# A change to a kernel

A Trainium2 kernel in raw Bass. Each change is traced through the code before it is run; then its result is given, and at the end why.

## The inputs

From the reference program:

~~~python
D_MODEL = 2048
BATCH = 1
SEQ = 256
DEPTH = 1
F32 = jnp.float32
CHUNK = 64
N_META = 16
N_MIXERS = 3
CONV_WIDTH = 31
MLA_HEADS = D_MODEL // 128
MLA_Q_LORA = D_MODEL // 4
MLA_KV_LORA = D_MODEL // 8
MLA_NOPE = 128
MLA_ROPE = 64
MLA_V = 128
ROPE_THETA = 10000.0
Q_BLOCK = 128
HGRN_HEAD_DIM = 128
HGRN_HEADS = D_MODEL // HGRN_HEAD_DIM
HGRN_BLOCK = 16
N_EXPERTS = 32
N_GROUPS = 4
EXPERTS_PER_GROUP = N_EXPERTS // N_GROUPS
TOP_K = 2
EXPERT_FF = D_MODEL // 4
MOE_BLOCK = 256
DEEPNORM_ALPHA = (2 * DEPTH) ** 0.25
DEEPNORM_BETA = (8 * DEPTH) ** -0.25
N_CONV_LAYERS = len(range(0, DEPTH, N_MIXERS))
N_MLA_LAYERS = len(range(1, DEPTH, N_MIXERS))
N_HGRN_LAYERS = len(range(2, DEPTH, N_MIXERS))
LN_EPS = 1e-5
RMS_EPS = 1e-6
kernel_name = 'hybrid_chunk_causal_conv_mla_hgrn2_moe'
~~~

The reference program's inputs, by name, type and shape:

~~~text
x: float32 [1, 256, 2048]
meta_tokens: float32 [16, 2048]
ln_mix_g: float32 [1, 2048]
ln_mix_b: float32 [1, 2048]
ln_ffn_g: float32 [1, 2048]
ln_ffn_b: float32 [1, 2048]
conv_pw1_w: float32 [1, 2048, 4096]
conv_pw1_b: float32 [1, 4096]
conv_dw_w: float32 [1, 31, 2048]
conv_dw_b: float32 [1, 2048]
conv_ln_g: float32 [1, 2048]
conv_ln_b: float32 [1, 2048]
conv_pw2_w: float32 [1, 2048, 2048]
conv_pw2_b: float32 [1, 2048]
mla_wdq: float32 [0, 2048, 512]
mla_q_norm_g: float32 [0, 512]
mla_wuq: float32 [0, 512, 3072]
mla_wdkv: float32 [0, 2048, 320]
mla_kv_norm_g: float32 [0, 256]
mla_wukv: float32 [0, 256, 4096]
mla_wo: float32 [0, 2048, 2048]
hgrn_w_in: float32 [0, 2048, 8192]
hgrn_lb_logits: float32 [1, 2048]
hgrn_norm_g: float32 [0, 128]
hgrn_wo: float32 [0, 2048, 2048]
router_w: float32 [2048, 32]
router_b: float32 [32]
moe_w_gate: float32 [1, 32, 2048, 512]
moe_w_up: float32 [1, 32, 2048, 512]
moe_w_down: float32 [1, 32, 512, 2048]
~~~

## The kernel

This version passes the check below. Parts that the changes do not touch are left out, as marked.

~~~python
import concourse.bass as bass
from concourse import mybir
from concourse.bass import ds
from contextlib import ExitStack
D = 2048
SEQ = 256
META = 16
LEN = META + SEQ
TAPS = 31
E = 32
GROUPS = 4
PER = E // GROUPS
FF = 512
P = 128
KT = D // P
TT = SEQ // P
SLOTS = 64
BLOCKS = SEQ // SLOTS
ALPHA = 2.0 ** 0.25
LN_EPS = 1e-5
PAD = TAPS - 1 - META
PAR = 5 + TAPS
RING = 12
RAW = 4
PARTS = 4
W1_CHUNKS = 2 * KT
W_CHUNKS = W1_CHUNKS + KT
QUAD = 4
QUADS = E // QUAD
PW2_LEAD = 2
MID_QUAD = 4
N_CONSTS = 9
BEGUN = 2
SUMMED = 4
DVE_TAPS = TAPS - BEGUN - SUMMED
WARM = 30
AFTER_LOGITS = 24
TERMS = 17
PAIR_OF = (0, 1, 2, 1)
TILE_OPS = DVE_TAPS + 3
SHIFT_TILES = 4
SHIFTED = ((0, 4),)
SQUARED = ((4, 8), (8, 12), (12, 14), (14, 15), (0, 4), (15, 16))
NORMED = ((0, 1), (1, 2), (2, 4), (4, 8), (8, 12), (12, 16))
def build(nc, xT_in, x_in, par_in, w1, w2, b2, ln1_g, ln1_b, ln2_g, ln2_b, rw_in, rb_in, wg, wu, wd, out):
    f32, bf16, u32, i32 = mybir.dt.float32, mybir.dt.bfloat16, mybir.dt.uint32, mybir.dt.int32
    f32r = mybir.dt.float32r
    ALU, ACT, AX = mybir.AluOpType, mybir.ActivationFunctionType, mybir.AxisListType
    ctx = ExitStack()
    with ctx:
        def sb(name, shape, dt=f32):
            return ctx.enter_context(nc.sbuf_tensor(name, shape, dt))
        def sem(name):
            return ctx.enter_context(nc.semaphore(name))
        def under(name, shape):
            with nc.sbuf_tensor(name, shape, f32r) as tensor:
                return tensor
        with nc.sbuf_tensor("ring_r", [P, RING, 2048], f32r) as ring_r, \
                nc.sbuf_tensor("xT_r", [P, KT, LEN], f32r) as xT_r:
# ... lines 60 to 71 left out
        gain_bias_r = under("gain_bias_r", [P, 2, D])
        b2_rows = gain_bias_r[0:2, 1, :]
        ln_parts = gain_bias_r[:, 0, 0:4 * KT].rearrange("p (w a k) -> p w a k", w=2, a=2)
        h_lo_all = sb("h_lo_all", [P, 2, D])
        gain, bias = (conv[:, 8 * a:8 * a + 8, :].rearrange("p k t -> p (k t)") for a in range(2))
        gain_cols, bias_cols = sb("gain_cols", [P, KT]), sb("bias_cols", [P, KT])
        gain_k, bias_k = sb("gain_k", [P, KT]), sb("bias_k", [P, KT])
        row_sums = sb("row_sums", [P, 2, E])
        offset = sb("offset", [P, TT, E])
        par = sb("par", [P, KT * PAR])
        glu_sig = sb("glu_sig", [P, 2, LEN])
        u = sb("u", [P, 2, PAD + LEN])
        terms_r = under("terms_r", [P, TERMS, SEQ])
        terms = sb("terms", [P, TERMS, SEQ])
        mean_sb, rstd_c, var_c, newton = (terms[:, m, :] for m in range(TERMS - 4, TERMS))
        total_c, shift = terms[:, TERMS - 6, :], terms[:, TERMS - 5, :]
        minus_half = sb("minus_half", [P, TT])
        ones = sb("ones", [P, P])
        mean_w = sb("mean_w", [P, P])
        ident = sb("ident", [P, P])
        ident_alpha = sb("ident_alpha", [P, P])
        b2_cols = sb("b2_cols", [P, KT])
        b2_parts = sb("b2_parts", [P, 2, KT], f32r)
        ones_r = sb("ones_r", [64, P], f32r)
        before = sb("before", [P, P], bf16)
        ones_b = sb("ones_b", [P, P], bf16)
        rw = sb("rw", [P, KT * E])
        logit_parts = glu_sig[:, 0, 0:SEQ]
        norm_tmp = glu_sig[:, 1, 0:TT]
        rb = sb("rb", [P, E])
        stats = sb("stats", [P, TT, 4, 6])
# ... lines 103 to 130 left out
        def by_k(t, g):
            return h[:, t, g * 1024:(g + 1) * 1024].rearrange("p (n c) -> p c n", c=8)
# ... lines 133 to 141 left out
        ps = ctx.enter_context(nc.psum_tensor("ps", [P, 8, 512], f32))
        def running(j):
            bank = 7 - j % 2
            return ps[:, bank, 0:SEQ], ps[:, bank, SEQ:2 * SEQ]
        def products_of(j):
            return terms[:, SUMMED * (j % 2):SUMMED * (j % 2) + SUMMED, :]
# ... lines 148 to 156 left out
        ps_shift, ps_mean, ps_var = ps[:, 5, 0:SEQ], ps[:, 5, 0:SEQ], ps[:, 4, 0:SEQ]
        ps_end = ps[:, 4:6, :]
        ps_gain = ps[:, 0:3, :]
        SCALED_BANK = (6, 7, 3, 4)
        ROWS_BANK = (6, 2)
        ROWS_AT = (0, 32)
# ... lines 163 to 174 left out
        w_hi = sem("w_hi")
# ... lines 176 to 178 left out
        s_hi_s, s_lo_s = sem("s_hi_s"), sem("s_lo_s")
        glu_s = sem("glu_s")
        made = sem("made")
        begun = sem("begun")
        taps = sem("taps")
        pool_terms = sem("pool_terms")
        pooled = sem("pooled")
        sums = sem("sums")
        kept = sem("kept")
        ones_r_s = sem("ones_r_s")
        b2_hi, b2_lo, b2_rows_s = sem("b2_hi"), sem("b2_lo"), sem("b2_rows_in")
        shift_ps, shifted = sem("shift_ps"), sem("shifted")
        centred = sem("centred")
        squared = sem("squared")
        var_in = sem("var_in")
        root = sem("root")
        var_ready = sem("var_ready")
        root_made = sem("root_made")
        pool_steps = sem("pool_steps")
        scaled = sem("scaled")
        silu_c = sem("silu_c")
        pw2 = sem("pw2")
        step = sem("step")
        cols_s = sem("cols_in")
        scaled_rw = sem("scaled_rw")
        rows_sum_in, sums_ps, sums_sb = sem("rows_sum_in"), sem("sums_ps"), sem("sums_sb")
        raw_0, raw_1 = sem("raw_0"), sem("raw_1")
        rows_ps = sem("rows_ps")
        ln_hi, ln_lo, ln_rows_s = sem("ln_hi"), sem("ln_lo"), sem("ln_rows_in")
        normed = sem("normed")
        hT_ps = sem("hT_ps")
# ... lines 210 to 241 left out
        def wait(eng, s, value):
            if isinstance(value, int) and value <= 0:
                return
            eng.wait_ge(s, value)
        w1_v = w1.rearrange("(p k) n -> p k n", k=KT)
        DVE_LOWS = (1,)
        def low_made(eng, n):
            if isinstance(n, int) and n <= max(DVE_LOWS):
                if n in DVE_LOWS:
                    eng.wait_ge(w_lo_dve, DVE_LOWS.index(n) + 1)
                else:
                    eng.wait_ge(w_lo, n + 1 - sum(m < n for m in DVE_LOWS))
            else:
                eng.wait_ge(w_lo, n + 1 - len(DVE_LOWS))
        def raw_slot(n):
            return n % RAW
        def hi_slot(n):
            return RAW + 2 * (n % PARTS)
        def lo_slot(n):
            return RAW + 2 * (n % PARTS) + 1
# ... lines 262 to 264 left out
        LOADS = [("gate", 0, 0), ("up", 0, 2), ("gate", 1, 4), ("up", 1, 6), ("down", 0, 8), ("down", 1, 10)]
        def landed_before(s):
            return W_CHUNKS // RAW if s < RAW else 0
        def chunk_used(eng, s, items):
            if not (isinstance(items, int) and items <= 0):
                eng.wait_ge(freed[s], items)
        def last_use(kind, s):
            return s // 4 * 4 + 3 if kind != "down" else s + 1
        def in_halves(n):
            return isinstance(n, int) and n == 1
        def normed_in(k):
            return [a <= k < b for a, b in NORMED].index(True)
        def in_advance(n):
            return isinstance(n, int) and n == 2
        def n_is_first(n):
            return isinstance(n, int) and n == 0
        UP_END, DOWN_END = 7, 11
        def expert_of(m):
            return m % E
        def block_of(m):
            return m // E
        def load_quads(eng):
            eng.wait_ge(pairs_s, 1)
            return eng.value_load(quads_i[0:1, 0:1], min_val=QUADS, max_val=BLOCKS * QUADS)
        def load_last(eng):
            return eng.value_load(quads_i[0:1, 1:2], min_val=QUADS - 1, max_val=BLOCKS * QUADS - 1)
        def load_late(eng):
            return eng.value_load(quads_i[0:1, 3:4], min_val=MID_QUAD, max_val=(BLOCKS - 1) * QUADS + MID_QUAD)
        def load_late_adds(eng):
            return eng.value_load(quads_i[0:1, 4:5], min_val=16 * MID_QUAD - 8,
                                  max_val=16 * ((BLOCKS - 1) * QUADS + MID_QUAD) - 8)
        def load_last_adds(eng):
            return eng.value_load(quads_i[0:1, 2:3], min_val=16 * (QUADS - 1) - 8, max_val=16 * (BLOCKS * QUADS - 1) - 8)
        @block.sync
        def _(sp):
            def pw1_chunks(i, xT_v=None):
                for c in range(8):
                    col = (c % 2) * D + (4 * i + c // 2) * P
                    if not (isinstance(i, int) and c < RAW):
                        low_made(sp, 8 * i + c - RAW)
                    if xT_v is not None and c < 2:
                        sp.dma_start(xT[:, 8 * c:8 * c + 8, :], xT_v[:, 8 * c:8 * c + 8, :]).then_inc(xT_in_s[c], 16)
                    sp.dma_start(ring[:, raw_slot(c), :].rearrange("p (k n) -> p k n", k=KT),
                                 w1_v[:, :, ds(col, P)]).then_inc(arrived[raw_slot(c)], 16)
                    if xT_v is not None and c == 2:
                        sp.dma_start(par[:, :], par_in).then_inc(par_s, 16)
                        sp.dma_start(b2_cols[:, :], b2.rearrange("o (p k) -> (o p) k", k=KT)).then_inc(b2_s, 16)
            def pw2_chunk(k):
                n = W1_CHUNKS + k
                low_made(sp, n - RAW)
                sp.dma_start(ring[:, raw_slot(n), :], w2[k * P:(k + 1) * P, :]).then_inc(arrived[raw_slot(n)], 16)
# ... lines 316 to 319 left out
            for dst, src in ((gain_cols, ln1_g), (bias_cols, ln1_b)):
                sp.dma_start(dst[:, :], src.rearrange("o (k p) -> p (o k)", p=P),
                             allow_slow_non_contiguous=True).then_inc(cols_s, 16)
            for dst, src in ((gain_k, ln1_g), (bias_k, ln1_b)):
                sp.dma_start(dst[:, :].rearrange("p (g c) -> p g c", g=2),
# ... lines 325 to 331 left out
            for k in range(RAW):
                pw2_chunk(k)
            sp.wait_ge(w_used, W1_CHUNKS)
            sp.dma_start(h[:, :, :], x_in.rearrange("(t p) d -> p t d", p=P)).then_inc(x_s, 16)
            for k in range(RAW, KT - 1):
# ... lines 337 to 388 left out
            def quad(i):
                for q in range(QUAD):
                    expert_chunks(QUAD * i + q, expert_of(QUAD * i + q), q)
# ... lines 392 to 413 left out
        def _(pool):
            n_marks = [0]
            def mark(ins):
                n_marks[0] += 1
                ins.then_inc(marks, 1)
                pool.wait_ge(marks, n_marks[0])
            def const(ins):
                ins.then_inc(consts, 1)
# ... lines 422 to 439 left out
            def low(n, c):
                pool.wait_ge(w_hi, n + 1)
                nc.gpsimd.tensor_tensor(ring_r[:, lo_slot(c), :], ring[:, raw_slot(c), :],
                                        ring_r[:, hi_slot(c), :].bitcast(f32), ALU.subtract).then_inc(w_lo, 1)
            def pool_sum(tile, j):
                part = products_of(j)
                last = isinstance(tile, int) and tile == KT - 1
                pool.wait_ge(pool_terms, tile + 1)
                nc.gpsimd.tensor_tensor(part[:, 0:2, :], part[:, 0:2, :], part[:, 2:4, :], ALU.add
                                        ).then_inc(pool_steps, 1)
                pool.wait_ge(pool_steps, tile + 1)
                nc.gpsimd.tensor_tensor(part[:, 0, :], part[:, 0, :], part[:, 1, :], ALU.add
                                        ).then_inc(pool_steps if last else pooled, 1)
                if last:
                    pool.wait_ge(pool_steps, KT + 1)
                    nc.gpsimd.tensor_tensor(part[:, 0, :], part[:, 0, :], shift, ALU.subtract).then_inc(pooled, 1)
            def low_pass(i, tiles=4):
                for j in range(tiles):
                    low(8 * i + 2 * j + PARTS, 2 * j % 4)
                    low(8 * i + 2 * j + 1 + PARTS, (2 * j + 1) % 4)
                    pool_sum(4 * i + j, j)
            def shift_tiles(a, b):
                pool.wait_ge(kept, b)
                pool.wait_ge(shifted, 1)
                part = conv[:, a:b, :]
                nc.gpsimd.tensor_tensor(part, part, shift.rearrange("p (o t) -> p o t", o=1)
                                        .broadcast_to([P, b - a, SEQ]), ALU.subtract).then_inc(centred, 1)
            def inverse_root(count, dst, var):
                pool.wait_ge(var_ready, count)
                nc.gpsimd.tensor_tensor(dst, var, minus_half[:, 0:dst.shape[1]], ALU.pow).then_inc(root_made, 1)
            for n in range(PARTS):
                if n not in DVE_LOWS:
                    low(n, n)
            pool.wait_ge(b2_hi, 1)
            nc.gpsimd.tensor_tensor(b2_parts[:, 1, :], b2_cols[:, :], b2_parts[:, 0, :].bitcast(f32),
                                    ALU.subtract).then_inc(b2_lo, 1)
            with pool.Fori(0, KT // 4 - 1) as i:
                low_pass(i)
            low_pass(KT // 4 - 1, tiles=3)
            for a, b in SHIFTED:
                shift_tiles(a, b)
            pool_sum(KT - 1, 3)
            for n in range(W1_CHUNKS + 2, W_CHUNKS):
                low(n, n % 4)
            for t in range(TT):
                inverse_root(1 + t, rstd[:, t:t + 1], mv[:, t, 1:2])
            pool.wait_ge(primed, 1)
            for n in range(4):
                t, g = n % 2, n // 2
                part = slice(8 * g, 8 * g + 8)
                pool.wait_ge(h_hi_s, n + 1)
                nc.gpsimd.tensor_tensor(h_lo[:, t, part, :], by_k(t, g), h_hi[:, t, part, :].bitcast(f32),
                                        ALU.subtract).then_inc(h_lo_s, 1)
            inverse_root(1 + TT, rstd[:, :], mv[:, :, 1])
            pool.wait_ge(bias2_s, 16)
            for c in range(4):
                cols = slice(c * 512, (c + 1) * 512)
                pool.wait_ge(scaled_r, c + 1)
                nc.gpsimd.tensor_tensor(result[:, 1, cols], result[:, 1, cols], bias[:, cols], ALU.add
                                        ).then_inc(out_pool, 1)
        @block.scalar
        def _(act):
            def preload(func):
                act.preload_act_table(func)
            def high(n, c):
                act.wait_ge(arrived[raw_slot(c)], 16 * (n - c) // RAW + 16 * (c // RAW) + 16)
                wait(act, w_used, n - PARTS + 1)
                nc.scalar.activation(ring_r[:, hi_slot(c), :], ring[:, raw_slot(c), :], ACT.Copy
                                     ).then_inc(w_hi, 1)
            preload(ACT.Sigmoid)
            for half in range(2):
# ... lines 511 to 516 left out
            act.wait_ge(b2_s, 16)
            nc.scalar.activation(b2_parts[:, 0, :], b2_cols[:, :], ACT.Copy).then_inc(b2_hi, 1)
            act.wait_ge(par_s, 16)
            def gates_of(i):
                for j in range(4):
# ... lines 522 to 525 left out
                    def gate():
                        act.wait_ge(w_used, 2 * tile + 2)
                        wait(act, made, tile - 1)
                        nc.scalar.activation(glu_sig[:, j % 2, :], ps[:, 2 * PAIR_OF[j] + 1, 0:LEN], ACT.Sigmoid,
                                             bias=par[:, ds(at + 1, 1)]).then_inc(glu_s, 1)
# ... lines 531 to 535 left out
                    else:
                        high(2 * tile + PARTS, 2 * j + PARTS)
                        gate()
                        if isinstance(i, int) and tile == SHIFT_TILES + 1:
                            act.wait_ge(shift_ps, 1)
                            nc.scalar.activation(shift, ps_shift, ACT.Copy, scale=KT / SHIFT_TILES).then_inc(shifted, 1)
                    if not last and not first:
                        high(2 * tile + 1 + PARTS, 2 * j + 1 + PARTS)
# ... lines 544 to 564 left out
            def keep_before(i, j):
                tile = 4 * i + j - 1
                act.wait_ge(taps, tile * TILE_OPS + TILE_OPS)
                nc.scalar.activation(conv[:, ds(tile, 1), :].rearrange("p o t -> p (o t)"),
                                     running((j + 3) % 4)[1], ACT.Copy).then_inc(kept, 1)
            gates_of(0)
            act.wait_ge(consts, N_CONSTS)
            nc.scalar.activation(ones_r[:, :], ones[0:64, :], ACT.Copy).then_inc(ones_r_s, 1)
            gates_of(1)
            with act.Fori(2, KT // 4 - 1) as i:
                gates_of(i)
            gates_of(KT // 4 - 1)
            for c, (a, b) in enumerate(SQUARED):
                if (a, b) in SHIFTED:
                    act.wait_ge(centred, SHIFTED.index((a, b)) + 1)
                else:
                    act.wait_ge(taps, (b - 1) * TILE_OPS + DVE_TAPS + (3 if b < KT else 2))
                nc.scalar.activation(squares[:, a:b, :], conv[:, a:b, :], ACT.Square).then_inc(squared, 1)
                if c == 2:
                    high(W1_CHUNKS + 3, 3)
            preload(ACT.Sqrt)
            act.wait_ge(var_in, 1)
            nc.scalar.activation(rstd_c, var_c, ACT.Sqrt).then_inc(root, 1)
            preload(ACT.Silu)
            for k in range(KT):
                if k == NORMED[-1][0]:
                    high(W1_CHUNKS + PARTS, PARTS)
                act.wait_ge(scaled, normed_in(k) + 1)
                nc.scalar.activation(conv[:, k, :], conv[:, k, :], ACT.Silu,
                                     scale=par[:, k * PAR + 3:k * PAR + 4],
                                     bias=par[:, k * PAR + 4:k * PAR + 5]).then_inc(silu_c, 1)
            act.wait_ge(cols_s, 64)
            for w, cols in enumerate((gain_k, bias_k)):
                nc.scalar.activation(ln_parts[:, w, 0, :], cols[:, :], ACT.Copy).then_inc(ln_hi, 1)
            for n in range(W1_CHUNKS + PARTS + 1, W_CHUNKS):
                high(n, n)
            preload(ACT.Sigmoid)
            for n in range(4, 4 * TT):
# ... lines 603 to 608 left out
            for n in range(4):
                t, half = n // 2, n % 2
                act.wait_ge(hT_ps, n + 1)
                nc.scalar.activation(hT[:, 8 * half:8 * half + 8, t * P:(t + 1) * P],
                                     ps[:, 4 * t + 2 * half:4 * t + 2 * half + 2, :]
                                     .rearrange("p b (k c) -> p (b k) c", c=P), ACT.Copy).then_inc(hT_sb, 1)
            act.wait_ge(logits, 1)
            nc.scalar.activation(logit_parts[:, 0:P], ps[:, 0, 0:P], ACT.Copy).then_inc(logit_sb, 1)
            def high_rows(n):
                t, g = n % 2, n // 2
                act.wait_ge(normed, t + 1)
                nc.scalar.activation(h_hi[:, t, 8 * g:8 * g + 8, :], by_k(t, g), ACT.Copy).then_inc(h_hi_s, 1)
            high_rows(0)
            act.wait_ge(logit_sum, 1)
# ... lines 623 to 627 left out
            def copy_x(i):
                chunk_used(act, UP_END, QUAD * i)
                for b in range(8):
                    act.wait_ge(x_ps, 8 * i + b + 1)
                    for k in (2 * b, 2 * b + 1):
                        ins = nc.scalar.activation(xgT[:, k, :, :].rearrange("p i s -> p (i s)"),
                                                   ps_x[:, b % 2, k % 2 * 256:(k % 2 + 1) * 256], ACT.Identity,
                                                   scale=gain_k[:, k:k + 1], bias=bias_k[:, k:k + 1])
                    ins.then_inc(x_sb, 1)
# ... lines 637 to 676 left out
            act.wait_ge(end_y[1], 3)
            nc.scalar.activation(ps_gain[:, 2, :], gain[:, 2 * 512:3 * 512], ACT.Copy).then_inc(gain_ps, 1)
            act.wait_ge(rstd_2, 1)
            for c in range(4):
                act.wait_ge(centred_g, c + 1)
                part = result[:, 1, c * 512:(c + 1) * 512]
                nc.scalar.activation(part, part, ACT.Copy, scale=rstd[:, 1:2]).then_inc(scaled_r, 1)
        @block.vector
        def _(dve):
            n_step, n_root = [0], [0]
            def done(ins):
                n_step[0] += 1
                ins.then_inc(step, 1)
                dve.wait_ge(step, n_step[0])
            def inverse_root(root, var, tmp):
                tmp = tmp[:, 0:1]
                n_root[0] += 1
                dve.wait_ge(root_made, n_root[0])
                refine(root, var, tmp)
            def refine(root, var, tmp, signal=None):
                done(nc.vector.tensor_tensor(tmp, root, root, ALU.mult))
                done(nc.vector.tensor_tensor(tmp, tmp, var, ALU.mult))
                done(nc.vector.tensor_scalar(tmp, tmp, -0.5, 1.5, ALU.mult, ALU.add))
                ins = nc.vector.tensor_tensor(root, root, tmp, ALU.mult)
                if signal is None:
                    done(ins)
                else:
                    ins.then_inc(signal, 1)
            done(nc.vector.memset(u[:, :, 0:PAD], 0.0))
            for half in range(2):
# ... lines 707 to 710 left out
                for n in DVE_LOWS if half == 1 else ():
                    dve.wait_ge(w_hi, n + 1)
                    nc.vector.tensor_tensor(ring_r[:, lo_slot(n), :], ring[:, raw_slot(n), :],
                                            ring_r[:, hi_slot(n), :].bitcast(f32), ALU.subtract).then_inc(w_lo_dve, 1)
            dve.wait_ge(par_s, 16)
            def make_u(tile):
                j = tile % 4
                dve.wait_ge(glu_s, tile + 1)
                nc.vector.scalar_tensor_tensor(
                    out=u[:, tile % 2, PAD:PAD + LEN], in0=ps[:, 2 * PAIR_OF[j], 0:LEN],
                    scalar=par[:, tile * PAR:tile * PAR + 1], in1=glu_sig[:, tile % 2, :],
                    op0=ALU.add, op1=ALU.mult).then_inc(made, 1)
            def conv_tile(tile):
                at = tile * PAR
# ... lines 725 to 728 left out
                for k in range(DVE_TAPS):
                    dst = sums_ab[k % 2]
                    if k > 1:
                        dve.wait_ge(taps, count + k - 1)
                    nc.vector.scalar_tensor_tensor(out=dst, in0=u[:, tile % 2, k:k + SEQ],
                                                   scalar=par[:, at + 5 + k:at + 6 + k], in1=dst,
                                                   op0=ALU.mult, op1=ALU.add).then_inc(taps, 1)
                if tile + 1 < KT:
                    make_u(tile + 1)
                rest = products_of(tile)[:, 0, :]
                dve.wait_ge(pooled, tile + 1)
                dve.wait_ge(taps, count + DVE_TAPS)
                nc.vector.tensor_tensor(rest, sums_ab[0], rest, ALU.add).then_inc(taps, 1)
                dve.wait_ge(taps, count + DVE_TAPS + 1)
                if tile == KT - 1:
                    nc.vector.tensor_tensor(conv[:, tile, :], sums_ab[1], rest, ALU.add).then_inc(taps, 1)
                    return
                nc.vector.tensor_tensor(sums_ab[1], sums_ab[1], rest, ALU.add).then_inc(taps, 1)
                dve.wait_ge(taps, count + DVE_TAPS + 2)
                if tile >= SHIFT_TILES:
                    dve.wait_ge(shifted, 1)
                    nc.vector.tensor_tensor(conv[:, tile, :], sums_ab[1], shift, ALU.subtract).then_inc(taps, 1)
                elif tile == 0:
                    nc.vector.tensor_copy(total_c, sums_ab[1]).then_inc(taps, 1)
                else:
                    nc.vector.tensor_tensor(total_c, sums_ab[1], total_c, ALU.add).then_inc(taps, 1)
            make_u(0)
            for tile in range(KT):
                conv_tile(tile)
            def over_tiles(row, a, b):
                return row.rearrange("p (o t) -> p o t", o=1).broadcast_to([P, b - a, SEQ])
            def centre_tiles(c):
                a, b = NORMED[c]
                dve.wait_ge(centred, len(SHIFTED))
                part = conv[:, a:b, :]
                done(nc.vector.tensor_tensor(part, part, over_tiles(mean_sb, a, b), ALU.subtract))
            def scale_tiles(c):
                a, b = NORMED[c]
                part = conv[:, a:b, :]
                nc.vector.tensor_tensor(part, part, over_tiles(rstd_c, a, b), ALU.mult).then_inc(scaled, 1)
            def split_tiles(c):
                a, b = NORMED[c]
                dve.wait_ge(silu_c, b)
                nc.vector.tensor_copy(s_hi[:, a:b, :], conv[:, a:b, :]).then_inc(s_hi_s, 1)
                dve.wait_ge(s_hi_s, c + 1)
                nc.vector.tensor_tensor(s_lo[:, a:b, :], conv[:, a:b, :], s_hi[:, a:b, :].bitcast(f32),
                                        ALU.subtract).then_inc(s_lo_s, 1)
            dve.wait_ge(sums, 1)
            done(nc.vector.tensor_copy(mean_sb, ps_mean))
            done(nc.vector.tensor_tensor(newton, ps_mean, mean_sb, ALU.mult))
            dve.wait_ge(sums, 2)
            nc.vector.scalar_tensor_tensor(out=var_c, in0=ps_var, scalar=LN_EPS, in1=newton,
                                           op0=ALU.add, op1=ALU.subtract).then_inc(var_in, 1)
            for c in range(2):
                centre_tiles(c)
            dve.wait_ge(root, 1)
            done(nc.vector.reciprocal(rstd_c, rstd_c))
            refine(rstd_c, var_c, newton)
            for c in range(2):
                scale_tiles(c)
            split_tiles(0)
            for c in range(2, len(NORMED)):
                centre_tiles(c)
                scale_tiles(c)
                split_tiles(c - 1)
            split_tiles(len(NORMED) - 1)
            dve.wait_ge(rw_s, 16)
            dve.wait_ge(cols_s, 64)
            rw_k = rw[:, :].rearrange("p (k e) -> p k e", e=E)
            for cols, dst in ((bias_cols, bias_rw.rearrange("p (k e) -> p k e", e=E)), (gain_cols, rw_k)):
                nc.vector.tensor_tensor(dst, rw_k, cols[:, :].rearrange("p (k o) -> p k o", o=1)
                                        .broadcast_to([P, KT, E]), ALU.mult).then_inc(scaled_rw, 1)
            dve.wait_ge(scaled_rw, 2)
            for a, part in enumerate((bias_rw, rw[:, :])):
# ... lines 803 to 808 left out
            def norm_stats(t):
                for c in range(4 if t == 0 else 0):
                    cols = slice(c * 512, (c + 1) * 512)
                    dve.wait_ge(pw2, c + 1)
                    nc.vector.scalar_tensor_tensor(out=h[:, 0, cols], in0=h[:, 0, cols], scalar=ALPHA, in1=ps[:, c, :],
                                                   op0=ALU.mult, op1=ALU.add).then_inc(raw_0, 1)
                for c in range(4):
                    dve.wait_ge((raw_0, raw_1)[t], c + 1)
                    ins = nc.vector.bn_stats(stats[:, t, c, :], h[:, t, c * 512:(c + 1) * 512])
                done(ins)
                done(nc.vector.bn_aggr(mv[:, t, :], stats[:, t, :, :].rearrange("p c s -> p (c s)")))
                nc.vector.tensor_scalar(mv[:, t, 1:2], mv[:, t, 1:2], LN_EPS, None, ALU.add).then_inc(var_ready, 1)
            def logit_offset(t):
                inverse_root(rstd[:, t:t + 1], mv[:, t, 1:2], norm_tmp)
                done(nc.vector.tensor_scalar(offset[:, t, :], row_sums[:, 1, :], mv[:, t, 0:1], rstd[:, t:t + 1],
                                             ALU.mult, ALU.mult))
                done(nc.vector.tensor_tensor(offset[:, t, :], row_sums[:, 0, :], offset[:, t, :], ALU.subtract))
            def normalise(t):
                dve.wait_ge(hT_ps, 2 + 2 * t)
                nc.vector.tensor_scalar(h[:, t, :], h[:, t, :], mv[:, t, 0:1], rstd[:, t:t + 1],
                                        ALU.subtract, ALU.mult).then_inc(normed, 1)
            norm_stats(0)
            dve.wait_ge(sums_ps, 1)
# ... lines 832 to 889 left out
            def pick_slots(i, rank=rank):
                wait(dve, x_ps, 8 * i)
                wait(dve, weighted, i)
                nc.vector.tensor_tensor(
                    pick[:, :, :, :],
                    slot_no[:, ds(block_of(QUAD * i), 1), :].rearrange("p (o i) s -> p o i s", o=1)
                    .broadcast_to([P, TT, QUAD, SLOTS]),
                    rank[:, :, ds(expert_of(QUAD * i), QUAD)].rearrange("p t (i o) -> p t i o", o=1)
                    .broadcast_to([P, TT, QUAD, SLOTS]), ALU.is_equal).then_inc(picked_s, 1)
# ... lines 899 to 931 left out
            def add_rows(adds, banks, skip_last=False):
                for k in banks:
                    if skip_last and k % 4 == 3:
                        continue
                    dve.wait_ge(add_ps, adds + k + 1)
                    part = h[:, k // 4, k % 4 * 512:(k % 4 + 1) * 512]
                    nc.vector.tensor_tensor(part, part, ps_add[:, k % 2, :], ALU.add).then_inc(added, 1)
            def scale_rows(half):
                dve.wait_ge(rows_ps, half + 1)
                part = h[:, :, half * 1024:(half + 1) * 1024]
                gain_1, bias_1 = (ps[:, bank:bank + 2, :].rearrange("p (o b) n -> p o (b n)", o=1)
                                  .broadcast_to([P, TT, 1024]) for bank in ROWS_BANK)
                nc.vector.scalar_tensor_tensor(out=part, in0=part, scalar=ALPHA, in1=gain_1,
                                               op0=ALU.mult, op1=ALU.mult).then_inc(total_0, 1)
                dve.wait_ge(total_0, 2 * half + 1)
                nc.vector.scalar_tensor_tensor(out=part, in0=bias_1, scalar=ALPHA, in1=part,
                                               op0=ALU.mult, op1=ALU.add).then_inc(total_0, 1)
                dve.wait_ge(total_0, 2 * half + 2)
            def quad(i, ends=False, adds=None):
# ... lines 951 to 965 left out
                for q in range(QUAD):
# ... lines 967 to 971 left out
                    up = 256 - q % 2 * 256
                    nc.vector.tensor_tensor(mid, act_sb, ps_gu[:, up:up + 256], ALU.mult).then_inc(mid_done, 1)
                    if combines:
                        add_rows((adds, 16 * i)[q // 2], range(0, 4), skip_last=ends and q == 2)
# ... lines 976 to 1006 left out
            def end_rows(c):
                dve.wait_ge(end_ps, c + 1)
                nc.vector.tensor_copy(y[SLOTS:P, c * 512 + 256:(c + 1) * 512], ps_y[SLOTS:P, c % 2, 0:256]
                                      ).then_inc(end_y[1], 1)
            def end_add(c):
                cols = slice(c * 512, (c + 1) * 512)
                for t in range(TT):
                    dve.wait_ge(add_ps, adds + 2 * c + t + 1)
                    if c < 3:
                        nc.vector.tensor_tensor(h[:, t, cols], h[:, t, cols], ps_add[:, t, :], ALU.add
                                                ).then_inc(added, 1)
                for t in range(TT):
                    if c < 3:
                        dve.wait_ge(added, adds - 2 + 2 * c + t + 1)
                    ins = nc.vector.bn_stats(stats[:, t, c, :], h[:, t, cols] if c < 3 else ps_end[:, t, :])
                return ins
# ... lines 1023 to 1034 left out
            def centre(t, c):
                cols = slice(c * 512, (c + 1) * 512)
                src, by = (h[:, t, cols], ps_gain[:, c, :]) if c < 3 else (ps_end[:, t, :], gain[:, cols])
                return nc.vector.scalar_tensor_tensor(
                    out=ps[:, SCALED_BANK[c], :] if t == 0 else result[:, 1, cols], in0=src,
                    scalar=mv[:, t, 0:1], in1=by, op0=ALU.subtract, op1=ALU.mult)
# ... lines 1041 to 1051 left out
            for c in range(5):
                if c < 4:
                    centre(0, c).then_inc(centred_0, 1)
                if c > 0:
                    cols = slice((c - 1) * 512, c * 512)
                    dve.wait_ge(centred_0, c)
                    nc.vector.scalar_tensor_tensor(out=result[:, 0, cols], in0=ps[:, SCALED_BANK[c - 1], :],
                                                   scalar=rstd[:, 0:1], in1=bias[:, cols],
                                                   op0=ALU.mult, op1=ALU.add).then_inc(out_dve, 1)
        @block.tensor
        def _(pe):
            def pw1_part(n, c, bank, part, ks):
                w_part, x_part = ((0, x_hi), (0, x_lo), (1, x_hi))[part]
                w = ring_r[:, (hi_slot(c), lo_slot(c))[w_part], :].rearrange("p (k n) -> p k n", k=KT)
                if part == 0:
                    pe.wait_ge(w_hi, n + 1)
                if part == 2:
                    low_made(pe, n)
                for k in ks:
                    mm = nc.tensor.matmul(ps[:, bank, 0:LEN], w[:, k, :], x_part[:, k, :],
                                          start=(part == 0 and k == 0), stop=(part == 2 and k == KT - 1))
                return mm
            def shift_mean():
                pe.wait_ge(consts, N_CONSTS)
                pe.wait_ge(made, 3)
                pe.wait_ge(glu_s, 3)
                pe.wait_ge(taps, SHIFT_TILES * TILE_OPS)
                nc.tensor.matmul(ps_shift, mean_w[:, :], total_c, start=True, stop=True).then_inc(shift_ps, 1)
            def pw1_pass(i, begin=0, shift_at=None):
                for c in range(begin, 8):
# ... lines 1082 to 1103 left out
            with pe.Fori(2, KT // 4) as i:
                pw1_pass(i)
            def prime_bias(bank):
                nc.tensor.matmul(ps[:, bank, :], ones_r[0:2, :], b2_rows[:, bank % 4 * 512:(bank % 4 + 1) * 512],
                                 start=True, stop=False)
            def prime_x(bank):
                return nc.tensor.matmul(ps[:, bank, :], ident_alpha[:, :],
                                        h[:, bank // 4, bank % 4 * 512:(bank % 4 + 1) * 512], start=False, stop=False)
            def squares_part(c):
                pe.wait_ge(squared, c + 1)
                for k in range(*SQUARED[c]):
                    mm = nc.tensor.matmul(ps_var, mean_w[:, :], squares[:, k, :], start=(k == SQUARED[0][0]),
                                          stop=(k == KT - 1))
                return mm
            def mean_part(k):
                pe.wait_ge(taps, k * TILE_OPS + DVE_TAPS + (3 if k < KT - 1 else 2))
                return nc.tensor.matmul(ps_mean, mean_w[:, :], conv[:, k, :], start=(k == SHIFT_TILES),
                                        stop=(k == KT - 1))
            def keep_warm(bank, count):
                slot = hi_slot(W1_CHUNKS)
                pe.wait_ge(w_hi, W1_CHUNKS + 1)
                for _ in range(count):
                    nc.tensor.matmul(ps[:, bank, :], ring_r[:, slot, 0:P], ring_r[:, slot, 0:512], start=True, stop=True)
            pe.wait_ge(consts, N_CONSTS)
            pe.wait_ge(made, KT - 1)
            pe.wait_ge(b2_rows_s, 32)
            pe.wait_ge(ones_r_s, 1)
            for bank in range(2):
                prime_bias(bank)
            for k in range(SHIFT_TILES, KT - 1):
                mean_part(k)
            pe.wait_ge(made, KT)
            for bank in range(2, 4):
                prime_bias(bank)
            for c in range(5):
                squares_part(c)
            pe.wait_ge(x_s, 16)
            keep_warm(7, 5)
            mean_part(KT - 1).then_inc(sums, 1)
            squares_part(5).then_inc(sums, 1)
            for bank in (7, 6):
                prime_bias(bank)
                prime_x(bank)
            pe.wait_ge(var_in, 1)
            keep_warm(4, 3)
            for bank in (4, 5):
                prime_bias(bank)
                mm = prime_x(bank)
            mm.then_inc(primed, 1)
            def pw2_part(t, k):
                n = W1_CHUNKS + k
                parts = ((s_hi, hi_slot(n)), (s_lo, hi_slot(n)), (s_hi, lo_slot(n)))
                order = [(part, nb) for nb in range(4) for part in range(3)] if k == KT - 1 \
                    else [(part, nb) for part in range(3) for nb in range(4)]
                for at, (part, nb) in enumerate(order):
                    if t == 0 and (part, nb) == (1, 0):
                        pe.wait_ge(s_lo_s, normed_in(k) + 1)
                    if t == 0 and (part, nb) == (2, 0):
                        low_made(pe, n)
                    s_part, slot = parts[part]
# ... lines 1164 to 1169 left out
            for step_k in range(KT + PW2_LEAD):
                if step_k < KT:
                    k = step_k
                    pe.wait_ge(s_hi_s, normed_in(k) + 1)
                    pe.wait_ge(w_hi, W1_CHUNKS + k + 1)
                    pw2_part(0, k)
                if step_k == KT:
                    pe.wait_ge(raw_0, 1)
                    pe.wait_ge(rows_sum_in, 2)
                    nc.tensor.matmul(ps_sums, ones[:, :], row_sums[:, :, :].rearrange("p a e -> p (a e)"),
                                     start=True, stop=True).then_inc(sums_ps, 1)
                if step_k >= PW2_LEAD:
                    k = step_k - PW2_LEAD
                    pw2_part(1, k).then_inc(w_used, 1)
            def keep_clock(count):
                for _ in range(count):
                    mm = nc.tensor.matmul(ps[:, 3, 0:P], ones[:, :], ones[:, :], start=True, stop=True)
                return mm
# ... lines 1188 to 1215 left out
            def gather(i, banks):
                pe.wait_ge(picked_s, i + 1)
                for b in banks:
                    wait(pe, x_sb, 8 * i + b - 1)
                    for kk in range(2):
                        for at, (part, t) in enumerate(((h_hi, 0), (h_hi, 1), (h_lo, 0), (h_lo, 1))):
                            mm = nc.tensor.matmul(ps_x[:, b % 2, kk * 256:(kk + 1) * 256],
                                                  part[:, t, 2 * b + kk, :],
                                                  pick[:, t, :, :].rearrange("p i s -> p (i s)"),
                                                  start=(at == 0), stop=(at == 3))
                    mm.then_inc(x_ps, 1)
            def rows_part(half):
                pe.wait_ge(ln_rows_s, 128)
                pe.wait_ge(pairs_s, 1)
                wait(pe, total_0, 2 * half)
                for at, bank in zip(ROWS_AT, ROWS_BANK):
                    for nb in range(2):
                        cols = slice(half * 1024 + nb * 512, half * 1024 + (nb + 1) * 512)
                        mm = nc.tensor.matmul(ps[:, bank + nb, :], ones_r[at:at + 2, :], rows_r[at:at + 2, cols],
                                              start=True, stop=True)
                mm.then_inc(rows_ps, 1)
            def landed(s, n):
                pe.wait_ge(arrived[s], 16 * (landed_before(s) + n) + 16)
            def combine(rows, pairs, adds, banks):
                pe.wait_ge(y_sb[0], rows)
                pe.wait_ge(y_sb[1], rows)
                pe.wait_ge(pT_sb, pairs)
                for k in banks:
                    t, cb = k // 4, k % 4
                    wait(pe, added, adds + max(k - 1, 0))
                    nc.tensor.matmul(ps_add[:, k % 2, :], pickT[:, t, :], y[:, cb * 512:(cb + 1) * 512],
                                     start=True, stop=True).then_inc(add_ps, 1)
            def combine_last(rows, pairs, adds, banks):
                pe.wait_ge(y_sb[0], rows)
# ... lines 1250 to 1260 left out
            def prime_end(adds):
                pe.wait_ge(added, adds)
                for t in range(TT):
                    nc.tensor.matmul(ps_end[:, t, :], ident[:, :], h[:, t, 3 * 512:4 * 512], start=True, stop=False)
# ... lines 1265 to 1280 left out
            def end_combine(c, adds):
                pe.wait_ge(end_y[0], c + 1)
                pe.wait_ge(end_y[1], c + 1)
                for t in range(TT):
                    if c < 3:
                        pe.wait_ge(added, adds + 2 * max(c - 1, 0) + (t + 1 if c else 0))
                    nc.tensor.matmul(ps_add[:, t, :] if c < 3 else ps_end[:, t, :], pickT[:, t, :],
                                     y[:, c * 512:(c + 1) * 512], start=(c < 3), stop=True).then_inc(add_ps, 1)
            def quad(i, ends=False, adds=None):
                if adds is None:
# ... lines 1291 to 1403 left out
def kernel(**inputs):
# ... lines 1405 to 1423 left out
    args = [nc.dram_tensor(n, a.shape, _mybir.dt.from_np(a.dtype), kind="ExternalInput").ap()
            for n, a in arrays.items()]
    out = nc.dram_tensor("out", (SEQ, D), _mybir.dt.float32, kind="ExternalOutput").ap()
# ... lines 1427 to 1430 left out
~~~

## The check

Each version is built for the chip and then run in the instruction-level simulator with its race detector on. The run must end, and the outputs must be finite and agree with the reference within bounds. A version can fail by a data race, a semaphore race, a deadlock, NaN or inf, wrong values, a read of memory that it has not written, or a refusal by the build. The simulator fills memory that was never written with NaN and refuses most reads of bytes that still belong to an earlier tile.

## Change 1, to the kernel above

~~~diff
--- before.py
+++ after.py
@@ -84,7 +84,7 @@
         terms_r = under("terms_r", [P, TERMS, SEQ])
         terms = sb("terms", [P, TERMS, SEQ])
         mean_sb, rstd_c, var_c, newton = (terms[:, m, :] for m in range(TERMS - 4, TERMS))
-        total_c, shift = terms[:, TERMS - 6, :], terms[:, TERMS - 5, :]
+        minus_root, total_c, shift = (terms[:, m, :] for m in range(TERMS - 7, TERMS - 4))
         minus_half = sb("minus_half", [P, TT])
         ones = sb("ones", [P, P])
         mean_w = sb("mean_w", [P, P])
@@ -191,7 +191,7 @@
         centred = sem("centred")
         squared = sem("squared")
         var_in = sem("var_in")
-        root = sem("root")
+        mean_2, root, root_2 = sem("mean_2"), sem("root"), sem("root_2")
         var_ready = sem("var_ready")
         root_made = sem("root_made")
         pool_steps = sem("pool_steps")
@@ -455,9 +455,13 @@
                     nc.gpsimd.tensor_tensor(part[:, 0, :], part[:, 0, :], shift, ALU.subtract).then_inc(pooled, 1)
             def low_pass(i, tiles=4):
                 for j in range(tiles):
+                    first = isinstance(i, int) and i + j == 0
+                    if first:
+                        pool_sum(0, 0)
                     low(8 * i + 2 * j + PARTS, 2 * j % 4)
                     low(8 * i + 2 * j + 1 + PARTS, (2 * j + 1) % 4)
-                    pool_sum(4 * i + j, j)
+                    if not first:
+                        pool_sum(4 * i + j, j)
             def shift_tiles(a, b):
                 pool.wait_ge(kept, b)
                 pool.wait_ge(shifted, 1)
@@ -473,7 +477,8 @@
             pool.wait_ge(b2_hi, 1)
             nc.gpsimd.tensor_tensor(b2_parts[:, 1, :], b2_cols[:, :], b2_parts[:, 0, :].bitcast(f32),
                                     ALU.subtract).then_inc(b2_lo, 1)
-            with pool.Fori(0, KT // 4 - 1) as i:
+            low_pass(0)
+            with pool.Fori(1, KT // 4 - 1) as i:
                 low_pass(i)
             low_pass(KT // 4 - 1, tiles=3)
             for a, b in SHIFTED:
@@ -582,9 +587,15 @@
                 nc.scalar.activation(squares[:, a:b, :], conv[:, a:b, :], ACT.Square).then_inc(squared, 1)
                 if c == 2:
                     high(W1_CHUNKS + 3, 3)
-            preload(ACT.Sqrt)
+                if c == len(SQUARED) - 2:
+                    preload(ACT.Abs_reciprocal_sqrt)
+            act.wait_ge(sums, 1)
+            nc.scalar.activation(newton, ps_mean, ACT.Square).then_inc(mean_2, 1)
             act.wait_ge(var_in, 1)
-            nc.scalar.activation(rstd_c, var_c, ACT.Sqrt).then_inc(root, 1)
+            nc.scalar.activation(rstd_c, var_c, ACT.Abs_reciprocal_sqrt).then_inc(root, 1)
+            act.wait_ge(root, 1)
+            nc.scalar.activation(newton, rstd_c, ACT.Square).then_inc(root_2, 1)
+            nc.scalar.activation(minus_root, rstd_c, ACT.Copy, scale=-0.5).then_inc(root_2, 1)
             preload(ACT.Silu)
             for k in range(KT):
                 if k == NORMED[-1][0]:
@@ -775,15 +786,17 @@
                                         ALU.subtract).then_inc(s_lo_s, 1)
             dve.wait_ge(sums, 1)
             done(nc.vector.tensor_copy(mean_sb, ps_mean))
-            done(nc.vector.tensor_tensor(newton, ps_mean, mean_sb, ALU.mult))
+            dve.wait_ge(mean_2, 1)
             dve.wait_ge(sums, 2)
             nc.vector.scalar_tensor_tensor(out=var_c, in0=ps_var, scalar=LN_EPS, in1=newton,
                                            op0=ALU.add, op1=ALU.subtract).then_inc(var_in, 1)
             for c in range(2):
                 centre_tiles(c)
-            dve.wait_ge(root, 1)
-            done(nc.vector.reciprocal(rstd_c, rstd_c))
-            refine(rstd_c, var_c, newton)
+            dve.wait_ge(root_2, 1)
+            done(nc.vector.tensor_tensor(newton, newton, var_c, ALU.mult))
+            dve.wait_ge(root_2, 2)
+            done(nc.vector.scalar_tensor_tensor(out=rstd_c, in0=newton, scalar=-3.0, in1=minus_root,
+                                                op0=ALU.add, op1=ALU.mult))
             for c in range(2):
                 scale_tiles(c)
             split_tiles(0)
@@ -1119,11 +1132,6 @@
                 pe.wait_ge(taps, k * TILE_OPS + DVE_TAPS + (3 if k < KT - 1 else 2))
                 return nc.tensor.matmul(ps_mean, mean_w[:, :], conv[:, k, :], start=(k == SHIFT_TILES),
                                         stop=(k == KT - 1))
-            def keep_warm(bank, count):
-                slot = hi_slot(W1_CHUNKS)
-                pe.wait_ge(w_hi, W1_CHUNKS + 1)
-                for _ in range(count):
-                    nc.tensor.matmul(ps[:, bank, :], ring_r[:, slot, 0:P], ring_r[:, slot, 0:512], start=True, stop=True)
             pe.wait_ge(consts, N_CONSTS)
             pe.wait_ge(made, KT - 1)
             pe.wait_ge(b2_rows_s, 32)
@@ -1138,14 +1146,13 @@
             for c in range(5):
                 squares_part(c)
             pe.wait_ge(x_s, 16)
-            keep_warm(7, 5)
+            prime_bias(7)
+            prime_x(7)
             mean_part(KT - 1).then_inc(sums, 1)
             squares_part(5).then_inc(sums, 1)
-            for bank in (7, 6):
-                prime_bias(bank)
-                prime_x(bank)
+            prime_bias(6)
+            prime_x(6)
             pe.wait_ge(var_in, 1)
-            keep_warm(4, 3)
             for bank in (4, 5):
                 prime_bias(bank)
                 mm = prime_x(bank)
~~~

### Trace

1. The hunks, in order.
 - `minus_root` becomes row 10 of `terms`; `total_c` and `shift` stay rows 11 and 12.
 - Semaphores `mean_2` and `root_2` are new.
 - `low_pass`: for tile 0, `pool_sum(0, 0)` moves ahead of `low(4, 0)` and `low(5, 1)`.
 - Pool's loop: trip 0 is unrolled, and Fori covers 1 and 2.
 - ScalarE: the table preload moves before the last square. A square of `ps_mean` (bank 5) into `newton` is added, Sqrt becomes `Abs_reciprocal_sqrt`, and two helper activations are added.
 - VectorE: the bank 5 product, the reciprocal and the four `refine` operations go; two operations replace them.
 - TensorE: `keep_warm` goes; bank 7 is primed before `mean_part(15)`, bank 6 after.

2. Rows. TERMS is 17, so `range(10, 13)` gives 10, 11, 12, and rows 13 to 16 are `mean_sb`, `rstd_c`, `var_c`, `newton`. `products_of` covers rows 0 to 3 and 4 to 7. Does row 10 collide? No printed line names it. Lines 148 to 156, which may place views of `terms_r`, are left out. No allocation grows. The names are local views with shape [128, 256], the same as `rstd_c`.

3. Pool for tile 0. The old order was low 4, low 5, sum 0; the new order is sum 0, low 4, low 5. Could the sum need something that needs low 4? It waits for `pool_terms` 1. The products need u of tile 0, hence `glu_s` 1, hence `w_used` 2, hence lows 0 and 1. Lows 0, 2 and 3 are made by Pool before `low_pass`, and low 1 by VectorE. None needs low 4.

4. ScalarE's own order matters too. `high(4)` needs chunk 4, loaded after low 0; `high(5)` needs low 1; `high(6)` and `high(7)` need lows 2 and 3. `high(8)` is the first that needs low 4, and it belongs to tile 2. A cycle exists only if tile 0's products are issued after `high(8)`. The issuing lines, in the unprinted part of `gates_of`, are left out. `keep_before(i, j)` waits for tile j-1's taps complete, which includes `pooled` for that tile, so products of tile 0 must precede the keep of tile 0, named with j=1. Gate 1 needs `w_used` 4, hence lows 0 to 3 only. The printed dependencies show no cycle.

5. Pool counts. Sum 0 raises `pool_steps` to 1 and waits for 1; `pooled` reaches 1. Tile 1 waits for 2, tile 8 for 9. The final `KT + 1` = 17 is unchanged. The lows keep their order 4, 5, 6, ..., so `low_made` values hold: low 4 waits for `w_lo` 4, met by lows 0, 2, 3, 4. Trips 0, 1, 2 and the last partial pass 3 cover tiles 0 to 14, then `pool_sum(15, 3)`. `first` is true only when i is the integer 0 and j is 0.

6. ScalarE up to the mean. SQUARED has six entries; `len - 2` is 4, so the preload follows the (0, 4) square. The next operation is a Square. Square c=5 is issued before `act.wait_ge(sums, 1)`, so `squares_part(5)` gets `squared` 6. `sums` 1 comes from `mean_part(15)`, which waits for VectorE's taps. No loop.

7. Bank 5. After `sums` 1, VectorE runs `tensor_copy(mean_sb, ps_mean)` and ScalarE runs `activation(newton, ps_mean, ACT.Square)`. Are they ordered? No line orders them: both begin on the same increment. Both only read, so no value depends on their order within the memory race rules. The Trainium skill's PSUM page says that on silicon ScalarE and VectorE reads of one bank × quadrant do collide, read against read. If the check's bank-conflict test includes pairs of reads, this fails. A race in the usual sense needs a write, and neither access writes bank 5. The concern remains open as a risk.

8. Writers of bank 5 around it. `mean_part(15)` finished before `sums` 1. The next writer, `prime_bias(5)`, follows `var_in` 1. VectorE issues the `var_c` operation after its copy's `done` and after `mean_2` 1, so both reads precede the prime. Bank 4, `ps_var`, is read by that same operation, whose completion gives `var_in`. Closed.

9. `newton`. ScalarE writes mean squared; VectorE waits for `mean_2` and computes var + eps - mean². ScalarE's second write follows `var_in`, so that read is complete. VectorE's product waits for `root_2` 1. `rstd_c` is squared and copied by ScalarE after `root` 1, and VectorE overwrites it only after `root_2` 2. The two `root_2` increments come from ScalarE in queue order, strict FIFO by the TensorE page of the Trainium skill. `minus_root` is written before `root_2` 2 and read after it.

10. Value. With y the root, `newton` = y²v, and the final operation gives (y²v - 3)(-0.5y) = y(1.5 - 0.5y²v), one Newton step. v is at least near 1e-5, positive. The operands are SBUF f32 throughout and the partitions agree. `done` counts itself, so fewer calls still match. The Trainium skill warns of accuracy for `Rsqrt`; it says nothing of `Abs_reciprocal_sqrt`. A small relative error e shrinks to about 1.5e², so even 1e-3 ends near 1e-6. Whether the build knows the function is not printed.

11. TensorE. `prime_bias(7)` and `prime_x(7)` now precede `mean_part(15)`. Bank 7 was `running` for tile 14. `squares_part(3)` implies `squared` 4, which ScalarE gave after tile 14's third closing operation, so VectorE has finished bank 7. `x_s` 16 is waited and `b2_rows_s` earlier. Bank 6 belongs to tile 15 and is primed after `mean_part(15)`, which waits for tile 15's last tap operation. Nothing printed between writes bank 7 again.

12. The removed `keep_warm` took a wait for `w_hi` 33. pw2's loop waits for `w_hi` `W1_CHUNKS + k + 1` itself, 33 at k=0, so nothing loses cover. The throwaway writes with `start=True` are not needed, because `prime_bias` starts each bank.

13. Weighing. Semaphore counts, Newton algebra and bank reuse close. The riskiest new access is ScalarE's read of bank 5 beside VectorE's copy. It is closed against writers by `mean_2` before `var_in`, and only a read-against-read conflict test would object. Next come the unprinted place of tile 0's products and acceptance of the new function. The forecast is a pass, with a bank conflict as the main alternative.

Verdict before the run: it passes the check (chance of passing: 70 in 100).

### Result

The version failed with a data race.

~~~text
PsumBankConflict: PSUM bank conflict (core 0): Activation READ(ps) and the earlier DVE READ(ps) both use PSUM bank 5, partitions 0-31, and nothing orders them: the earlier instruction is DVE instruction #468 and engine Activation is only synchronized with DVE instructions through #467.
Prior Instruction I-2746 : DVE TensorCopy wait:S[sums]>=1 out=[dt.float32@terms_set+3328:[[4352, 128], [1, 256]]] in=[dt.float32@ps_set+2560:[[4096, 128], [1, 256]]]  update:S[step]++1
Current Instruction I-1212 : ACT Activation wait:S[sums]>=1 out=[dt.float32@terms_set+4096:[[4352, 128], [1, 256]]] in=[dt.float32@ps_set+2560:[[4096, 128], [1, 256]], 0, 1, 0] func=ActivationFunctionType.Square  update:S[mean_2]++1
~~~

## Trying a fix

Step 7 found this fault: I-1212 is ScalarE's square and I-2746 VectorE's copy, both waiting only for `sums` 1 and reading `ps_set+2560`, which is bank 5. The repair can order them; squaring `mean_sb` after the copy's signal also takes ScalarE off the bank.

~~~diff
--- before.py
+++ after.py
@@ -192,5 +192,5 @@
         squared = sem("squared")
         var_in = sem("var_in")
-        mean_2, root, root_2 = sem("mean_2"), sem("root"), sem("root_2")
+        mean_in, mean_2, root, root_2 = sem("mean_in"), sem("mean_2"), sem("root"), sem("root_2")
         var_ready = sem("var_ready")
         root_made = sem("root_made")
@@ -590,6 +590,6 @@
                 if c == len(SQUARED) - 2:
                     preload(ACT.Abs_reciprocal_sqrt)
-            act.wait_ge(sums, 1)
-            nc.scalar.activation(newton, ps_mean, ACT.Square).then_inc(mean_2, 1)
+            act.wait_ge(mean_in, 1)
+            nc.scalar.activation(newton, mean_sb, ACT.Square).then_inc(mean_2, 1)
             act.wait_ge(var_in, 1)
             nc.scalar.activation(rstd_c, var_c, ACT.Abs_reciprocal_sqrt).then_inc(root, 1)
@@ -786,5 +786,6 @@
                                         ALU.subtract).then_inc(s_lo_s, 1)
             dve.wait_ge(sums, 1)
-            done(nc.vector.tensor_copy(mean_sb, ps_mean))
+            nc.vector.tensor_copy(mean_sb, ps_mean).then_inc(mean_in, 1)
+            dve.wait_ge(mean_in, 1)
             dve.wait_ge(mean_2, 1)
             dve.wait_ge(sums, 2)
~~~

Only VectorE now reads bank 5 there, and ScalarE reads `mean_sb` after `mean_in` 1. VectorE waits for the same count before it goes on, and `done` counts its own calls, so dropping one shifts nothing. No cycle forms, because the copy needs only `sums` 1. One more semaphore must fit. Row 10 of `terms`, which left-out views may share, and the new root function were possibly not reached by the failed run; they are the remaining risks. Chance of passing: 85 in 100.

The patched version passed the check.

The run confirms that the cause was right and that the rest of the change passes with it; the patched version was not run on a chip. The patch cures the fault: ScalarE leaves bank 5 and squares the SBUF copy. It gives up the overlap of copy and square. VectorE's own `mean_in` wait adds no order beyond the `mean_2` wait that follows it. The forecast's worry about row 10 was a guess at left-out lines.

## Why change 1 failed

The deciding rule, on the Trainium skill's PSUM page, is that two engines may not touch one bank × quadrant at the same time, reads against reads included. Before the change VectorE made both reads of `ps_mean`, the second after the copy's `done`. A chip would be exposed too: that page reports ScalarE-read with VectorE-read raising `PSUM_COLLISION` and mostly returning wrong data when the streams overlap. This kernel was not run on one.

The trace in hindsight. Step 7 cited the read-against-read rule, then set it aside: "A race in the usual sense needs a write". It left open whether the check counts pairs of reads, although the skill page includes them; the result shows that it does. With nothing from the copy to ScalarE, the order was missing whatever the timing. Its reason that "no value depends on their order" does not carry over to a chip, where colliding reads can return wrong data.

Step 13 repeated the error in its weighing: it named this access the riskiest and relied on its being "closed against writers by `mean_2` before `var_in`". That is true of the later write of bank 5 by `prime_bias(5)`, but the chain does not order the other reader. The 70 for a pass did not follow from the facts of step 7.

The patched version keeps the new root, the moved priming and the new Pool order, so no further fault shows in simulation.

To carry over. When a change moves one of two PSUM reads to another engine, check that a semaphore wait, or a chain of them, orders the two reads against each other if they share a bank and quadrant; that neither one writes is no defence.
